# Transformer block with forgetting attention, mLSTM and gated feed-forward

A Trainium2 kernel in raw Bass, and a series of changes to it. Each change is traced through the code, then its result is given.

The kernel runs one block for 1024 tokens of width 1024 by giving each engine its own program. SP loads weight units into a three-slot ring. ACT and another engine split each unit into high and low parts, counted by `w_hi` and `w_lo`, and PE multiplies them. In the `PAIRS` loop PE, ACT and DVE walk the list `fox_steps`, which mixes dense projections with the attention of two heads, and the `ML_STEPS` loop walks `ml_steps` in the same way. In the `PAIRS` loop PSUM banks 0 and 1 take projections, banks 2 to 5 norm means and scores, bank 6 transposes and bank 7 attention outputs. Order between engines comes from explicit semaphore counts, and in the loops most of them grow with the loop index.

## The inputs

The reference program's inputs, by name, type and shape:

~~~text
x: float32 [1, 1024, 1024]
g_mix: float32 [1, 1024]
w_in: float32 [1, 1024, 5648]
b_fox_f: float32 [1, 8]
g_q_fox: float32 [1, 64]
g_k_fox: float32 [1, 64]
conv_w: float32 [1, 4, 1024]
conv_b: float32 [1, 1024]
b_mlstm_i: float32 [1, 4]
b_mlstm_f: float32 [1, 4]
g_mlstm_h: float32 [1, 512]
w_fox_out: float32 [1, 512, 1024]
w_mlstm_out: float32 [1, 512, 1024]
w_o: float32 [1, 1024, 1024]
g_ffn: float32 [1, 1024]
w_gate: float32 [1, 1024, 2816]
w_up: float32 [1, 1024, 2816]
w_down: float32 [1, 2816, 1024]
~~~

## The kernel

This version passes the check below. Parts that the changes do not touch are left out, as marked.

~~~python
from contextlib import ExitStack
import numpy as np
import concourse.bass as bass
from concourse import mybir
F32 = mybir.dt.float32
F32R = mybir.dt.float32r
BF16 = mybir.dt.bfloat16
ACT = mybir.ActivationFunctionType
ALU = mybir.AluOpType
AX_X = mybir.AxisListType.X
P = 128
SEQ = 1024
D_MODEL = 1024
KT = D_MODEL // P
TT = SEQ // P
HALF = SEQ // 2
FOX_HEADS, FOX_DIM = 8, 64
FOX_WIDTH = FOX_HEADS * FOX_DIM
PAIRS = FOX_HEADS // 2
ML_HEADS, ML_DIM = 4, 128
ML_WIDTH = ML_HEADS * ML_DIM
CHUNK = 128
CHUNKS = SEQ // CHUNK
TAPS = 4
D_FF = 2816
FT = D_FF // P
EPS = 1e-6
MASKED = -1e30
LOWEST = -3e38
COL = {}
# ... lines 31 to 36 left out
IN_WIDTH = _at
ROW_FA, ROW_IB, ROW_FB = 0, 32, 64
GATE_ROWS = ROW_FB + ML_HEADS
RING = 3
U_GATES = 0
U_VALUES = 1
U_FOX = U_VALUES + 8
FOX_UNITS = 6
U_ML = U_FOX + PAIRS * FOX_UNITS
ML_UNITS = 3
ML_STEPS = CHUNKS // 2
U_MERGE = U_ML + ML_STEPS * ML_UNITS
U_FFN = U_MERGE + 2 * KT
U_END = U_FFN + 3 * FT
assert U_FOX % RING == 0 and FOX_UNITS % RING == 0 and ML_UNITS % RING == 0 and U_MERGE % RING == 0
G_IN_FOX = PAIRS
N_TAPS_COLS = TAPS + 1
N_CONST = 13
def raw_count(n, rounds):
    return n // RING + (1 if n % RING else 0) + rounds
def ml_stores(q, j):
    before = 4 + 2 * PAIRS
    return before + 2 * q + (j == 2) if j % 2 == 0 else before + q
TURN_GAP, VALUES_GAP = 3, 6
ATTEND_AFTER = 20
def fox_schedule():
    def half(j, h):
        return ([("unit", j)] if h == 0 else []) + [("dense", j, h, a, a + 1) for a in range(24)] + [("half", j, h)]
    def then(j, h, x, xh):
        steps = half(j, h)
        return steps[:7] + [("norm", x, xh)] + steps[7:] + [("parts", x, xh)]
    head = half(0, 0) + then(0, 1, 0, 0) + then(1, 0, 0, 1) + then(1, 1, 1, 0) + then(2, 0, 1, 1)
    rest = half(2, 1) + [e for j in (3, 4, 5) for h in (0, 1) for e in half(j, h)]
    steps = 2 * TT
    attend, gap = [[("scores", 0), ("exp", 0), ("scores", 1), ("exp", 1)]], [0]
    for s in range(steps):
        group = [("turn", s, 0)]
        if s + 2 < steps:
            group.append(("scores", s + 2))
        if s // 2 >= 4:
            if s + 2 >= steps:
                attend.append(group)
                gap.append(TURN_GAP)
                group = []
            group.append(("turn", s, 1))
        if s + 2 < steps:
            group.append(("exp", s + 2))
        attend += [group, [("values", s)]]
        gap += [TURN_GAP, VALUES_GAP if s // 2 >= 4 else TURN_GAP + 1]
    n_mm = sum(e[0] == "dense" for e in rest)
    out, seen, used, later = [], 0, 0, []
    for e in rest:
        if e[0] == "dense":
            while used < len(attend) and sum(gap[:used + 1]) * (n_mm - ATTEND_AFTER) <= (seen - ATTEND_AFTER) * sum(gap):
                out += attend[used]
                used += 1
            while later and seen >= later[0][0]:
                out.append(later.pop(0)[1])
            seen += 1
        out.append(e)
        if e[0] == "half" and e[1] in (2, 3) and e[2] == 1:
            later += [(seen + 5 * n, ("conv", e[1], n)) for n in range(TAPS)] + [(seen + 21, ("silu", e[1]))]
    assert not later
    return head + out + [x for a in attend[used:] for x in a]
def ml_schedule():
    steps = [("kq", 0), ("num", 0), ("state", 0), ("kq", 1), ("out", 0), ("num", 1), ("flip", 0), ("state", 1),
             ("out", 1), ("flip", 1)]
    at = [0, 18, 34, 54, 58, 74, 84, 90, 104, 138]
    out, seen = [], 0
    for j in range(ML_UNITS):
        for h in (0, 1):
            if h == 0:
                out.append(("unit", j))
            for a in range(24):
                while at and at[0] <= seen:
                    out.append(steps.pop(0))
                    at.pop(0)
                out.append(("dense", j, h, a, a + 1))
                seen += 1
            out.append(("half", j, h))
    return out + steps
def turn_fill(s, part):
    i = s // 2
    return (s if i < 4 else 8 + 2 * (s - 8)) + part
FILLS = turn_fill(2 * TT - 1, 1) + 1
ML_STEP_COUNT = {"kq": 5, "num": 7, "state": 4, "out": 7, "flip": 1}
ML_SETUP = 3
ML_OFFSET = {}
ML_V_STEPS = 0
# ... lines 126 to 129 left out
Y_BANKS = (4, 5, 7, 6, 2, 3, 4, 5)
X_START = 16
DOWN_START = 16
def ml_at(q, kind, c, steps):
    return ML_SETUP + ML_V_STEPS * q + ML_OFFSET[kind, c] + steps
def hybrid_block(nc, x, g_mix, w_in, b_fox_f, g_q_fox, g_k_fox, conv_w, conv_b, b_mlstm_i, b_mlstm_f,
# ... lines 136 to 139 left out
    d_qk = nc.dram_tensor("d_qk", (2 * ML_HEADS, P, SEQ), F32, kind="Internal").ap()
    d_v = nc.dram_tensor("d_v", (TT, P, ML_WIDTH), F32, kind="Internal").ap()
    d_ob = nc.dram_tensor("d_ob", (ML_HEADS, P, SEQ), F32, kind="Internal").ap()
    d_g = nc.dram_tensor("d_g", (2 * KT, P, SEQ), F32, kind="Internal").ap()
    d_c = nc.dram_tensor("d_c", (4, FOX_HEADS, SEQ), F32R, kind="Internal").ap()
    d_m = nc.dram_tensor("d_m", (2, ML_HEADS, SEQ), F32, kind="Internal").ap()
    x_tiles = x[0].rearrange("(t p) d -> t p d", p=P)
    out_tiles = out[0].rearrange("(t p) d -> t p d", p=P)
    def w_cols(w, col, n=P):
        return w.rearrange("(k p) n -> p k n", p=P)[:, :, bass.ds(col, n)]
    with ExitStack() as ctx:
        def sb(name, shape, dt=F32, where=ctx):
            return where.enter_context(nc.sbuf_tensor(name, shape, dt))
        def sem(name):
            return ctx.enter_context(nc.semaphore(name))
# ... lines 155 to 177 left out
        def chunk_buffers(n, where):
            return (sb(f"qc{n}", [P, ML_HEADS, CHUNK], where=where), sb(f"kc{n}", [P, ML_HEADS, CHUNK], where=where),
                    sb(f"vc{n}", [P, ML_HEADS, ML_DIM + 1], where=where),
                    sb(f"m_rows{n}", [P, 2, ML_HEADS, CHUNK], where=where),
                    sb(f"oc{n}", [P, ML_HEADS, CHUNK], where=where))
# ... lines 183 to 186 left out
        with ExitStack() as gates:
            V = sb("V", [P, TT, FOX_WIDTH], where=gates)
# ... lines 189 to 198 left out
        with ExitStack() as mid:
            sb("fox_V", [P, TT, FOX_WIDTH], where=mid)
            QHL = sb("QHL", [P, 2, SEQ], F32R, where=mid)
            KHH = sb("KHH", [P, 2, SEQ], F32R, where=mid)
            Y = sb("Y", [P, TT, FOX_WIDTH], where=mid)
            QHC = sb("QHC", [P, 2, SEQ], F32R, where=mid)
            KLC = sb("KLC", [P, 2, SEQ], F32R, where=mid)
        with ExitStack() as mlo:
            sb("ml_before_", [P, 6, 2 * SEQ], where=mlo)
            YB = sb("YB", [P, ML_HEADS, SEQ], where=mlo)
        with ExitStack() as mlp:
            chunk1 = chunk_buffers(1, mlp)
            state = sb("state", [P, ML_HEADS, ML_DIM + 1], where=mlp)
            HN = sb("HN", [P, ML_WIDTH], where=mlp)
        with ExitStack() as late:
            X = sb("X", [P, TT, D_MODEL], where=late)
            scale = sb("scale", [P, TT, P], where=late)
            dump = sb("dump", [P, 4, D_MODEL], where=late)
        big = ctx.enter_context(nc.sbuf_tensor("big_region", [P, 2 * TT * D_MODEL], F32))
        with ExitStack() as fox:
            stage = sb("stage", [P, 2, SEQ], where=fox)
            sq = sb("sq", [P, HALF], where=fox)
            root = sb("root", [P, HALF], where=fox)
            prob = sb("prob", [P, 2, SEQ], where=fox)
            probT = sb("probT", [P, TT, P], where=fox)
            qk_raw = sb("qk_raw", [P, 2, SEQ], where=fox)
            conv_in = sb("conv_in", [P, TAPS - 1 + SEQ], where=fox)
            conv_acc = sb("conv_acc", [P, SEQ], where=fox)
        with ExitStack() as gates2:
            sb("gates_before_", [P, 3, SEQ], where=gates2)
            c_parts = sb("c_parts", [FOX_HEADS, 4, SEQ], F32R, where=gates2)
        with ExitStack() as mlt:
            sb("ml_stage_", [P, 2, SEQ], where=mlt)
            decay = sb("decay", [P, ML_HEADS, CHUNK], where=mlt)
            qs = sb("qs", [P, ML_HEADS, CHUNK], where=mlt)
            sw = sb("sw", [P, ML_HEADS, CHUNK], where=mlt)
            kw = sb("kw", [P, ML_HEADS, ML_DIM], where=mlt)
            hb = sb("hb", [P, ML_HEADS, ML_DIM], where=mlt)
# ... lines 237 to 244 left out
        PS = ctx.enter_context(nc.psum_tensor("PS", [P, 8, HALF], F32))
        def score_row(s):
            bank = 2 + 2 * (s % 2)
            return PS[:, bank:bank + 2, :].rearrange("p b n -> p (b n)")[:, 0:(s // 2 + 1) * P]
# ... lines 249 to 321 left out
        def w_tile(parts, slot):
            return parts[:, slot, :].rearrange("p (k n) -> p k n", k=KT)
        def hi_lo(product, hi_a, lo_a, hi_b, lo_b, first, last):
            product(hi_a, hi_b, first, False)
            product(hi_a, lo_b, False, False)
            return product(lo_a, hi_b, False, last)
        block = ctx.enter_context(nc.Block())
        @block.tensor
        def _(pe):
            def product(dst):
                return lambda a, b, start, stop: pe.matmul(dst, a, b, start=start, stop=stop)
            def dense(bank, slot, half, a, b):
                tokens = slice(half * HALF, (half + 1) * HALF)
                hi, lo = w_tile(W_hi, slot), w_tile(W_lo, slot)
                for n in range(a, b):
                    k, part = divmod(n, 3)
                    w = (hi, hi, lo)[part][:, k, :]
                    act = (actT_hi, actT_lo, actT_hi)[part][:, k, tokens]
                    last = pe.matmul(PS[:, bank, :], w, act, start=n == 0, stop=n == 23)
                return last
            def norm_turn(round_, h, tiles, src, scales):
                for k in tiles:
                    if k >= 4:
                        pe.wait_ge(act_lo, 4 * KT * round_ + h * KT + k - 3)
                    for j in range(4):
                        t = 4 * h + j
                        last = pe.matmul(PS[:, 4 * h + k % 4, j * P:(j + 1) * P], src[:, t, k * P:(k + 1) * P],
                                         scales[:, t, :], start=True, stop=True)
                    last.then_inc(turned, 1)
# ... lines 351 to 354 left out
            pe.wait_ge(act_lo, KT)
            pe.wait_ge(w_lo, 1)
            dense(0, 0, 0, 0, 24).then_inc(gate_mm, 1)
            norm_turn(0, 1, range(4, KT), X0, scale0)
# ... lines 359 to 370 left out
            for b in range(2):
                for u in range(4):
                    n = U_VALUES + 4 * b + u
                    slot = n % RING
                    pe.wait_ge(w_lo, n + 1)
                    for t in range(TT):
                        if u == 0 and b == 0 and t < 2:
# ... lines 378 to 398 left out
            with pe.Fori(0, PAIRS) as p:
                for step in fox_steps:
                    kind, *at = step
                    if kind == "unit":
                        j, = at
                        pe.wait_ge(w_lo, U_FOX + FOX_UNITS * p + j + 1)
                    elif kind == "dense":
                        j, h, a, b = at
                        if a == 0:
                            pe.wait_ge(tile_out, 2 * FOX_UNITS * p + 2 * j + h + 1)
                        last = dense(h, j % RING, h, a, b)
                        if b == 24:
                            last.then_inc(tile_mm, 1)
                    elif kind == "norm":
                        q_or_k, h = at
                        pe.wait_ge(val_out, 2 * TT)
                        pe.wait_ge(sq_set, 4 * p + 2 * q_or_k + h + 1)
                        pe.matmul(PS[:, 2 + 2 * q_or_k + h, :], head_mean[:], sq[:], start=True,
                                  stop=True).then_inc(mean_mm, 1)
                    elif kind == "scores":
                        s, = at
                        i, hd = divmod(s, 2)
                        length = (i + 1) * P
                        if s == 0:
                            pe.wait_ge(qk_set, 8 * p + 8)
                            pe.wait_ge(qk_hi, 16 * (p + 1))
                            pe.wait_ge(c_in[0], 32 * (p + 1))
                            pe.wait_ge(c_in[1], 32 * (p + 1))
                        if s >= 2:
                            pe.wait_ge(prob_set, 2 * TT * p + s - 1)
                        rows = slice(0, (FOX_DIM + 4, P)[hd])
                        passes = ((QHL[:, hd, i * P:(i + 1) * P], KHH[:, hd, :]),
                                  (QHC[rows, hd, i * P:(i + 1) * P], KLC[rows, hd, :]))
                        bank = 2 + 2 * (s % 2)
                        for part in range(0, length, HALF):
# ... lines 434 to 457 left out
                    elif kind == "values":
                        s, = at
                        i, hd = divmod(s, 2)
                        pe.wait_ge(probT_set[0], 2 * TT * p + s + 1)
                        if i >= 4:
                            pe.wait_ge(probT_set[1], TT * p + s - 7)
                        if s:
                            pe.wait_ge(y_set, 2 * TT * p + s)
                        for b in range(i + 1):
                            head = bass.ds(p * P + hd * FOX_DIM, FOX_DIM)
                            last = pe.matmul(PS[:, 7, 0:FOX_DIM], probT[:, b, :], V[:, b, head],
                                             start=b == 0, stop=b == i)
                        last.then_inc(y_mm, 1)
            pe.wait_ge(ml_v, ML_SETUP)
            with pe.Fori(0, ML_STEPS) as q:
                for step in ml_steps:
                    kind, *at = step
                    if kind == "unit":
                        j, = at
                        pe.wait_ge(w_lo, U_ML + ML_UNITS * q + j + 1)
                    elif kind == "dense":
                        j, h, a, b = at
# ... lines 480 to 531 left out
            def down(slot, a_slot, tile, groups):
                for g in groups:
                    t, c = divmod(g, 2)
                    pe.wait_ge(x_add, X_START + 16 * tile + g - 3)
                    tok, cols = slice(t * P, (t + 1) * P), slice(c * 512, (c + 1) * 512)
                    last = hi_lo(product(PS[:, 4 + g % 4, :]), A_hi[:, a_slot, tok], A_lo[:, a_slot, tok],
                                 W_hi[:, slot, cols], W_lo[:, slot, cols], True, True)
                    last.then_inc(down_mm, 1)
            def ready(n, tile, halves=2):
                pe.wait_ge(w_lo, n + 1)
                pe.wait_ge(a_lo, 2 * tile + halves)
            def branches(m, n, slot, down_unit, down_slot, a_slot):
                pe.wait_ge(w_lo, n + 1)
                hi, lo = w_tile(W_hi, slot), w_tile(W_lo, slot)
                for b in range(2):
                    if b:
                        ready(down_unit, m - 1)
                    for h in range(2):
                        tokens = slice(h * HALF, (h + 1) * HALF)
                        pe.wait_ge(mix_v, 6 * (m - 1) + (1, 2, 3, 5)[2 * b + h])
                        for i in range(4):
# ... lines 553 to 557 left out
                            if b:
                                g = 8 * h + 2 * i
                                down(down_slot, a_slot, m - 1, (g, g + 1))
            pe.wait_ge(w_lo, U_MERGE + 1)
            pe.wait_ge(tile_out, 2 + 2 * (U_MERGE - U_FOX))
            hi, lo = w_tile(W_hi, 0), w_tile(W_lo, 0)
            for b in range(2):
# ... lines 565 to 626 left out
        def _(act):
            def split(n, rounds=0):
                slot = n % RING
                act.wait_ge(w_raw[slot], 16 * raw_count(n, rounds))
                act.activation(W_hi[:, slot, :], W_raw[:, slot, :], ACT.Copy).then_inc(w_hi, 1)
# ... lines 632 to 642 left out
            def norm_hi(round_, h, tiles):
                for k in tiles:
                    act.wait_ge(turned, 3 * KT * round_ + h * KT + k + 1)
                    act.activation(actT_hi[:, k, h * HALF:(h + 1) * HALF], PS[:, 4 * h + k % 4, :], ACT.Copy,
                                   scale=g_cols[:, round_, k:k + 1]).then_inc(act_hi, 1)
# ... lines 648 to 651 left out
            act.wait_ge(gate_raw, 48)
            act.activation(W_hi[:, 0, :], W_raw[:, 0, :], ACT.Copy).then_inc(w_hi, 1)
            act.wait_ge(gains_in, 32)
            norm_hi(0, 0, range(KT))
# ... lines 656 to 685 left out
            for t in range(TT):
                act.wait_ge(val_mm, TT + t + 1)
                if t >= 2:
                    act.wait_ge(stored[t % 2], 16 * (t // 2))
                act.activation(stage[:, t % 2, 0:ML_WIDTH], PS[:, t, :], ACT.Copy).then_inc(val_out, 1)
            act.wait_ge(rows_out, 48)
            with act.Fori(0, PAIRS) as p:
                for step in fox_steps:
                    kind, *at = step
                    if kind == "unit":
                        j, = at
                        act.wait_ge(tile_mm, 2 + 2 * FOX_UNITS * p + 2 * j)
                        split(U_FOX + j + 2, FOX_UNITS // RING * p)
                    elif kind == "half":
# ... lines 700 to 714 left out
                        else:
                            if h == 0:
                                act.wait_ge(stored[j % 2], 16 * (4 + 2 * p + 1))
                            act.wait_ge(tile_mm, n + 3)
                            act.activation(stage[:, j % 2, tokens], PS[:, h, :], ACT.Tanh,
# ... lines 720 to 727 left out
                    elif kind == "parts":
# ... lines 729 to 732 left out
                        for dst, to, frm in ((QHL, upper, upper), (QHL, lower, lower), (QHC, upper, upper),
# ... lines 734 to 736 left out
                            act.activation(dst[to, int(frm is lower), tokens], qk_raw[frm, x_, tokens],
                                           ACT.Copy).then_inc(qk_hi, 1)
                    elif kind == "silu":
                        j, = at
                        act.wait_ge(stored[j % 2], 16 * (4 + 2 * p))
                        act.wait_ge(conv_step, 4 * (2 * p + j - 2) + 4)
                        act.activation(stage[:, j % 2, :], conv_acc[:], ACT.Tanh, scale=0.5).then_inc(tanh_set, 1)
                    elif kind == "turn" and at[1] == 0:
                        s = at[0]
                        n = min(4, s // 2 + 1)
                        if s:
                            act.wait_ge(y_mm, 2 * TT * p + s)
                        act.wait_ge(prob_turn, FILLS * p + turn_fill(s, 0) + 1)
                        act.activation(probT[:, 0:n, :].rearrange("p b q -> p (b q)"), PS[:, 6, 0:n * P],
                                       ACT.Copy).then_inc(probT_set[0], 1)
                    elif kind == "exp":
                        s, = at
                        length = (s // 2 + 1) * P
                        if s >= 2:
                            act.wait_ge(prob_turn, FILLS * p + turn_fill(s - 2, int((s - 2) // 2 >= 4)) + 1)
                            act.wait_ge(rinv_set, 2 * TT * p + s - 1)
                        act.wait_ge(nmax_set, 2 * TT * p + s + 1)
                        act.activation(prob[:, s % 2, 0:length], score_row(s), ACT.Exp, bias=nmax[:, s % 2:s % 2 + 1],
                                       accum_out=psumrow[:, s % 2:s % 2 + 1]).then_inc(prob_set, 1)
            with act.Fori(0, ML_STEPS) as q:
                for step in ml_steps:
                    kind, *at = step
                    if kind == "unit":
                        j, = at
                        act.wait_ge(tile_mm, 2 + 2 * FOX_UNITS * PAIRS + 2 * ML_UNITS * q + 2 * j)
                        split(U_ML + j + 2, ML_UNITS // RING * q)
                    elif kind == "half":
                        j, h = at
                        n = 2 * FOX_UNITS * PAIRS + 2 * ML_UNITS * q + 2 * j + h
                        if h == 0:
                            act.wait_ge(stored[j % 2], 16 * ml_stores(q, j))
                        act.wait_ge(tile_mm, n + 3)
                        act.activation(stage[:, j % 2, h * HALF:(h + 1) * HALF], PS[:, h, :], ACT.Tanh,
# ... lines 775 to 784 left out
            for b in range(2):
# ... lines 786 to 795 left out
                if b == 0:
                    act.wait_ge(tile_mm, 2 + 2 * (U_MERGE - U_FOX))
                    split(U_MERGE + 2)
                    act.wait_ge(ml_v, ML_SETUP + ML_STEPS * ML_V_STEPS)
            def merge_hi(m, a_slot, h):
                act.wait_ge(mix_v, 6 * m + 4 + 2 * h)
                act.activation(A_hi[:, a_slot, h * HALF:(h + 1) * HALF], sg[:, 0, h * HALF:(h + 1) * HALF],
                               ACT.Copy).then_inc(a_hi, 1)
            act.wait_ge(stored[0], 16 * ml_stores(ML_STEPS, 0))
            act.wait_ge(stored[1], 16 * ml_stores(ML_STEPS, 1))
            merge_hi(0, 0, 0)
            merge_hi(0, 0, 1)
# ... lines 808 to 824 left out
            def added(t):
                act.wait_ge(x_add, X_START + 16 * (KT - 1) + 2 * t + 2)
# ... lines 827 to 831 left out
            def gate_tanh(m, h):
                act.wait_ge(gu_mm, 4 * m + h + 1)
                act.activation(sg[:, 0, h * HALF:(h + 1) * HALF], PS[:, h, :], ACT.Tanh,
                               scale=0.5).then_inc(tanh_g, 1)
            def glu_hi(m, h, a_slot):
                act.wait_ge(glu_b, 2 * m + h + 1)
                act.activation(A_hi[:, a_slot, h * HALF:(h + 1) * HALF], sg[:, 1, h * HALF:(h + 1) * HALF],
                               ACT.Copy).then_inc(a_hi, 1)
# ... lines 840 to 863 left out
        def _(dve):
            def split(n, rounds=0):
                slot = n % RING
                dve.wait_ge(w_hi, n + RING * rounds + 1)
                dve.tensor_tensor(W_lo[:, slot, :], W_raw[:, slot, :], W_hi[:, slot, :].bitcast(F32),
                                  ALU.subtract).then_inc(w_lo, 1)
            def scale_diagonals(round_, h, scales):
                dve.wait_ge(rooted, 2 * round_ + h + 1)
                dve.reciprocal(stat[:, 2, 4 * h:4 * h + 4], stat[:, 1, 4 * h:4 * h + 4]).then_inc(scaled, 1)
                dve.wait_ge(scaled, 10 * round_ + 5 * h + 1)
                for t in range(4 * h, 4 * h + 4):
                    dve.tensor_scalar(scales[:, t, :], ident[:], stat[:, 2, t:t + 1], None,
                                      ALU.mult).then_inc(scaled, 1)
            def norm_lo(round_, h, tiles):
                for k in tiles:
                    tokens = slice(h * HALF, (h + 1) * HALF)
                    dve.wait_ge(act_hi, 4 * KT * round_ + h * KT + k + 1)
                    dve.scalar_tensor_tensor(actT_lo[:, k, tokens], PS[:, 4 * h + k % 4, :],
                                             g_cols[:, round_, k:k + 1], actT_hi[:, k, tokens].bitcast(F32),
                                             ALU.mult, ALU.subtract).then_inc(act_lo, 1)
# ... lines 884 to 887 left out
            for hd in range(2):
                at = slice(hd * FOX_DIM, (hd + 1) * FOX_DIM)
                dve.memset(head_mean[at, at], 1.0 / FOX_DIM).then_inc(cols_set, 1)
            dve.wait_ge(const_set, 8)
            scale_diagonals(0, 0, scale0)
# ... lines 893 to 895 left out
            dve.wait_ge(const_in, 16 * N_CONST)
            dve.tensor_scalar(g_qk[:, 0:1], g_qk[:, 0:1], FOX_DIM ** -0.5, None, ALU.mult).then_inc(cols_set, 1)
            dve.tensor_scalar(g_ml[:], g_ml[:], 0.5, None, ALU.mult).then_inc(cols_set, 1)
            ml = slice(ROW_FB, ROW_FB + ML_HEADS)
# ... lines 900 to 909 left out
            dve.memset(starts, 0.0).then_inc(gate_v, 1)
            dve.wait_ge(w_lo, RING)
            split(3)
            dve.wait_ge(gate_a, 4)
# ... lines 914 to 920 left out
            def ends(row):
                return row.rearrange("p (c t) -> p c t", t=CHUNK)[:, 0:CHUNKS - 1, CHUNK - 1]
# ... lines 923 to 947 left out
            for i, rows_of in enumerate((QHC, KLC)):
                whole = rows_of[:].bitcast(F32)
                dve.memset(whole[FOX_DIM:FOX_DIM + 4, 0, :], 1.0).then_inc(ones_set, 1)
                dve.memset(whole[0:FOX_DIM, 1, :], 0.0).then_inc(ones_set, 1)
                dve.wait_ge(ones_set, 3 * i + 2)
                dve.memset(whole[0:4, 1, :], 1.0).then_inc(ones_set, 1)
            with dve.Fori(0, PAIRS) as p:
                for step in fox_steps:
                    kind, *at = step
                    if kind == "unit":
                        j, = at
                        split(U_FOX + j + 2, FOX_UNITS // RING * p)
                    elif kind == "half":
                        j, h = at
                        n = 2 * FOX_UNITS * p + 2 * j + h
                        if h == 0 or j < 4:
                            continue
                        dve.wait_ge(tile_out, n + 3)
                        if j == 4:
                            dve.tensor_scalar(stage[:, j % 2, :], stage[:, j % 2, :], 1.0, g_ml[:, bass.ds(p, 1)],
                                              ALU.add, ALU.mult).then_inc(tile_set, 1)
                        else:
                            dve.tensor_scalar(stage[:, j % 2, :], stage[:, j % 2, :], 0.5, 0.5, ALU.mult,
                                              ALU.add).then_inc(tile_set, 1)
                    elif kind == "conv":
# ... lines 973 to 975 left out
                        if n == 0:
                            dve.wait_ge(tile_out, 2 * FOX_UNITS * p + 2 * j + 4)
                            dve.tensor_scalar(conv_acc[:], conv_in[:, tap:tap + SEQ], taps[:, tile, tap].opt(),
                                              taps[:, tile, TAPS].opt(), ALU.mult, ALU.add).then_inc(conv_step, 1)
# ... lines 980 to 992 left out
                    elif kind == "parts":
                        x_, h = at
                        tokens = slice(h * HALF, (h + 1) * HALF)
                        for hd in range(2):
# ... lines 997 to 999 left out
                            dst = KLC[rows, hd, tokens] if x_ else QHL[other, hd, tokens]
                            dve.wait_ge(qk_hi, 16 * p + 8 * x_ + 4 * h + hd + 1)
                            dve.tensor_tensor(dst, qk_raw[rows, x_, tokens], hi,
                                              ALU.subtract).then_inc(qk_set, 1)
                    elif kind == "silu":
                        j, = at
# ... lines 1006 to 1013 left out
                    elif kind == "scores":
                        s, = at
                        dve.wait_ge(score_mm, 2 * TT * p + s + 2)
                        dve.tensor_reduce(nmax[:, s % 2:s % 2 + 1], score_row(s), AX_X, ALU.max,
                                          negate=True).then_inc(nmax_set, 1)
                    elif kind == "turn":
                        s, part = at
                        n = s // 2 + 1 - 4
                        if part == 0:
                            dve.wait_ge(prob_set, 2 * TT * p + s + 1)
                            dve.reciprocal(rinv[:, s % 2:s % 2 + 1],
                                           psumrow[:, s % 2:s % 2 + 1]).then_inc(rinv_set, 1)
                        else:
                            dve.wait_ge(y_mm, 2 * TT * p + s)
                            dve.wait_ge(prob_turn, FILLS * p + turn_fill(s, 1) + 1)
                            dve.tensor_copy(probT[:, 4:4 + n, :].rearrange("p b q -> p (b q)"),
                                            PS[:, 6, 0:n * P]).then_inc(probT_set[1], 1)
                    elif kind == "values":
                        s, = at
                        i, hd = divmod(s, 2)
                        n = 2 * TT * p + s
                        dve.wait_ge(rinv_set, n + 1)
                        dve.wait_ge(y_mm, n + 1)
                        dve.tensor_scalar(Y[:, i, bass.ds(p * P + hd * FOX_DIM, FOX_DIM)], PS[:, 7, 0:FOX_DIM],
                                          rinv[:, hd:hd + 1], None, ALU.mult).then_inc(y_set, 1)
            for c in range(2):
                dve.memset(vc[c][:, :, ML_DIM:ML_DIM + 1], 1.0).then_inc(ml_v, 1)
            dve.memset(state[:].rearrange("p h n -> p (h n)"), 0.0).then_inc(ml_v, 1)
            with dve.Fori(0, ML_STEPS) as q:
                for step in ml_steps:
                    kind, *at = step
                    if kind == "unit":
                        j, = at
                        split(U_ML + j + 2, ML_UNITS // RING * q)
                        continue
                    if kind == "half":
                        j, h = at
                        if h:
                            dve.wait_ge(tile_out, 2 * FOX_UNITS * PAIRS + 2 * ML_UNITS * q + 2 * j + h + 3)
                            dve.tensor_scalar(stage[:, j % 2, :], stage[:, j % 2, :], 0.5, 0.5, ALU.mult,
                                              ALU.add).then_inc(tile_set, 1)
# ... lines 1055 to 1059 left out
                    def step_done(n, kind=kind, c=c):
                        dve.wait_ge(ml_v, ml_at(q, kind, c, n))
                    def by_head(cols):
                        return cols.unsqueeze(2).to_broadcast([P, ML_HEADS, CHUNK])
# ... lines 1064 to 1131 left out
            def piece_lo(b, h, i):
                n = 4 * h + i
                tokens = slice(h * HALF, (h + 1) * HALF)
                src = YB[:, i, tokens] if b else PS[:, Y_BANKS[n], :]
                dve.wait_ge(act_hi, 2 * KT + 8 * b + n + 1)
                dve.tensor_tensor(actT_lo[:, 4 * b + i, tokens], src, actT_hi[:, 4 * b + i, tokens].bitcast(F32),
                                  ALU.subtract).then_inc(act_lo, 1)
            def add_down(tile, groups=range(16)):
                for g in groups:
                    t, c = divmod(g, 2)
                    cols = slice(c * 512, (c + 1) * 512)
                    dve.wait_ge(x_add, X_START + 16 * (tile - 1) + g + 1)
                    dve.wait_ge(down_mm, DOWN_START + 16 * tile + g + 1)
                    dve.tensor_tensor(X[:, t, cols], X[:, t, cols], PS[:, 4 + g % 4, :],
                                      ALU.add).then_inc(x_add, 1)
            def a_lo_part(tile, h, a_slot, src):
                tokens = slice(h * HALF, (h + 1) * HALF)
                dve.wait_ge(a_hi, 2 * tile + h + 1)
                dve.tensor_tensor(A_lo[:, a_slot, tokens], sg[:, src, tokens],
                                  A_hi[:, a_slot, tokens].bitcast(F32), ALU.subtract).then_inc(a_lo, 1)
            def mix_fox(m):
                dve.wait_ge(g_in[0], 16 * (m + 1))
                for h in range(2):
                    tokens = slice(h * HALF, (h + 1) * HALF)
                    dve.wait_ge(br_mm, 4 * m + h + 1)
                    dve.tensor_tensor(sg[:, 0, tokens], PS[:, h, :], sg[:, 0, tokens], ALU.mult).then_inc(mix_v, 1)
            def mix_ml(m, h):
                tokens = slice(h * HALF, (h + 1) * HALF)
                dve.wait_ge(g_in[1], 16 * (m + 1))
                dve.wait_ge(br_mm, 4 * m + h + 3)
                dve.tensor_tensor(sg[:, 1, tokens], PS[:, 2 + h, :], sg[:, 1, tokens], ALU.mult).then_inc(mix_v, 1)
                dve.wait_ge(mix_v, 6 * m + 3 + 2 * h)
                dve.tensor_tensor(sg[:, 0, tokens], sg[:, 0, tokens], sg[:, 1, tokens], ALU.add).then_inc(mix_v, 1)
# ... lines 1165 to 1200 left out
            def glu_gate(m, h):
                tokens = slice(h * HALF, (h + 1) * HALF)
                dve.wait_ge(tanh_g, 2 * m + h + 1)
                dve.scalar_tensor_tensor(sg[:, 0, tokens], sg[:, 0, tokens], 1.0, PS[:, h, :], ALU.add,
                                         ALU.mult).then_inc(glu_a, 1)
            def glu_up(m, h):
                tokens = slice(h * HALF, (h + 1) * HALF)
                dve.wait_ge(glu_a, 2 * m + h + 1)
                dve.wait_ge(gu_mm, 4 * m + h + 3)
                dve.scalar_tensor_tensor(sg[:, 1, tokens], sg[:, 0, tokens], 0.5, PS[:, 2 + h, :], ALU.mult,
                                         ALU.mult).then_inc(glu_b, 1)
# ... lines 1212 to 1239 left out
        def _(sp):
# ... lines 1241 to 1248 left out
            def load(n, slot, src, free=True):
                if free:
                    sp.wait_ge(w_lo, n - 2)
                sp.dma_start(w_tile(W_raw, slot), src).then_inc(w_raw[slot], 16)
            for b, name in enumerate(("va", "vb")):
                for u in range(4):
                    n = U_VALUES + 4 * b + u
                    if n >= RING:
                        sp.wait_ge(w_lo, n - 2)
                    src = w_in[2 * u * P:2 * (u + 1) * P, COL[name]:COL[name] + 512]
                    sp.dma_start(W_raw[:, n % RING, :].rearrange("p (k n) -> p k n", k=2),
# ... lines 1260 to 1267 left out
            def load_branches(n, slot, m):
                sp.wait_ge(w_lo, n - 2)
                raw = w_tile(W_raw, slot)
                sp.dma_start(raw[:, 0:4, :], w_cols(w_fox_out, P * m)).then_inc(w_first, 16)
                sp.wait_ge(w_first, 16 * (m + 1))
                sp.dma_start(raw[:, 4:8, :], w_cols(w_mlstm_out, P * m)).then_inc(w_raw[slot], 16)
            def load_rows(n, slot, w, tile):
                sp.wait_ge(w_lo, n - 2)
                sp.dma_start(W_raw[:, slot, :],
                             w.rearrange("(k p) n -> k p n", p=P)[bass.ds(tile, 1)].rearrange("a p n -> (a p) n"))\
                    .then_inc(w_raw[slot], 16)
# ... lines 1279 to 1310 left out
        def _(pool):
            def wait(signal, count):
                pool.wait_ge(signal, count)
                pool.sem_inc(transfer_due, 1)
# ... lines 1315 to 1328 left out
            for i, g in enumerate((g_mix, g_ffn)):
                pool.dma_start(g_cols[:, i, :], g[0].rearrange("(k p) -> p k", p=P),
                               allow_slow_non_contiguous=True).then_inc(gains_in, 16)
            pool.wait_ge(gate_zero, 2)
            consts = (
                [(gate_bias[row:row + n, :], b[0].rearrange("(p a) -> p a", a=1))
                 for row, b, n in ((ROW_FA, b_fox_f, FOX_HEADS), (ROW_IB, b_mlstm_i, ML_HEADS),
                                   (ROW_FB, b_mlstm_f, ML_HEADS))]
                + [(g_qk[hd * FOX_DIM:(hd + 1) * FOX_DIM, i:i + 1], g[0].rearrange("(p a) -> p a", a=1))
                   for i, g in enumerate((g_q_fox, g_k_fox)) for hd in range(2)]
                + [(g_ml[:], g_mlstm_h[0].rearrange("(k p) -> p k", p=P))]
                + [(taps[:, :, tap], conv_w[tap].rearrange("(k p) -> p k", p=P)) for tap in range(TAPS)]
                + [(taps[:, :, TAPS], conv_b[0].rearrange("(k p) -> p k", p=P))])
            assert len(consts) == N_CONST
            for dst, src in consts:
                pool.dma_start(dst, src, allow_slow_non_contiguous=True).then_inc(const_in, 16)
            def split(n):
                slot = n % RING
                pool.wait_ge(w_hi, n + 1)
                pool.tensor_tensor(W_lo[:, slot, :], W_raw[:, slot, :], W_hi[:, slot, :].bitcast(F32),
                                   ALU.subtract).then_inc(w_lo, 1)
            for n in range(RING):
                split(n)
            rows = slice(ROW_FB, ROW_FB + ML_HEADS)
            pool.wait_ge(gate_a, 8)
            pool.wait_ge(gate_v, 18)
            for dst, src in ((d_c.rearrange("k h n -> h k n"), c_parts[:]),
                             (d_m[0], negs[rows, :]), (d_m[1], wi_em[rows, 0, :])):
                pool.dma_start(dst, src).then_inc(rows_out, 16)
            for t in range(TT):
                pool.wait_ge(val_out, TT + t + 1)
                pool.dma_start(d_v[t], stage[:, t % 2, 0:ML_WIDTH]).then_inc(stored[t % 2], 16)
            def store(dst, slot):
                pool.dma_start(dst, stage[:, slot, :]).then_inc(stored[slot], 16)
            def one(d, at):
                return d[bass.ds(at, 1)].rearrange("a p n -> (a p) n")
            pool.wait_ge(rows_out, 48)
            pool.wait_ge(ones_set, 6)
            def load_c(p):
                wait(score_mm, 2 * TT * p + 1)
                for hd, q_row in enumerate((FOX_DIM, 0)):
                    for i, rows_of in enumerate((QHC, KLC)):
                        rows = slice(q_row + 2 * i, q_row + 2 * i + 2)
                        pool.dma_start(rows_of[rows, hd:hd + 1, :],
                                       d_c[2 * i:2 * i + 2, bass.ds(2 * p + hd, 1), :]).then_inc(c_in[i], 16)
            def store_tile(p, n):
                wait(tile_set, 4 * p + n + 1)
                store(one((d_qk, d_qk, d_ob, d_g)[n], p + ML_HEADS if n == 1 else p), n % 2)
            def load_chunk(n, c):
                tok = bass.ds(CHUNK * n, CHUNK)
                for i in range(2):
                    pool.dma_start(m_rows[c][:, i, :, :], d_m[i, :, tok].partition_broadcast(P))\
                        .then_inc(chunk_in[3 + i][c], 16)
                pool.dma_start(qc[c][:], d_qk[0:ML_HEADS, :, tok].rearrange("h p t -> p h t"))\
                    .then_inc(chunk_in[0][c], 16)
                pool.dma_start(kc[c][:], d_qk[ML_HEADS:2 * ML_HEADS, :, tok].rearrange("h p t -> p h t"))\
                    .then_inc(chunk_in[1][c], 16)
                pool.dma_start(vc[c][:, :, 0:ML_DIM],
                               one(d_v, n).rearrange("p (h n) -> p h n", h=ML_HEADS)).then_inc(chunk_in[2][c], 16)
            def load_o(n, c):
                pool.dma_start(oc[c][:], d_ob[:, :, bass.ds(CHUNK * n, CHUNK)].rearrange("h p t -> p h t"))\
                    .then_inc(chunk_in[5][c], 16)
            with pool.Fori(0, PAIRS - 1) as p:
                load_c(p)
                for n in range(4):
                    store_tile(p, n)
            load_c(PAIRS - 1)
            store_tile(PAIRS - 1, 0)
            store_tile(PAIRS - 1, 1)
            pool.wait_ge(stored[0], 16 * (4 + 2 * PAIRS - 1))
            pool.wait_ge(stored[1], 16 * (4 + 2 * PAIRS - 1))
            load_chunk(0, 0)
            store_tile(PAIRS - 1, 2)
            store_tile(PAIRS - 1, 3)
            pool.wait_ge(stored[0], 16 * (4 + 2 * PAIRS))
            load_o(0, 0)
            pool.wait_ge(ml_v, ML_SETUP)
            load_chunk(1, 1)
            load_o(1, 1)
            def ml_stage(q, more):
                for step in ml_steps:
                    kind, *at = step
                    if kind == "half" and at[1] == 1:
                        j = at[0]
                        wait(tile_set, 4 * PAIRS + ML_UNITS * q + j + 1)
                        store(one(d_g, G_IN_FOX + ML_UNITS * q + j), j % 2)
                    elif kind == "out" and more:
# ... lines 1416 to 1418 left out
                    elif kind == "flip":
# ... lines 1420 to 1423 left out
                        elif c == 0:
                            pool.wait_ge(stored[0], 16 * ml_stores(ML_STEPS - 1, 0))
                            pool.wait_ge(stored[1], 16 * ml_stores(ML_STEPS - 1, 1))
                            load_g(0)
            def load_g(m):
                for i in range(2):
                    pool.dma_start(sg[:, i, :], one(d_g, m + KT * i)).then_inc(g_in[i], 16)
            with pool.Fori(0, ML_STEPS - 1) as q:
                ml_stage(q, True)
            ml_stage(ML_STEPS - 1, False)
            pool.wait_ge(stored[0], 16 * ml_stores(ML_STEPS, 0))
            pool.wait_ge(stored[1], 16 * ml_stores(ML_STEPS, 1))
            with pool.Fori(1, KT) as m:
                wait(a_lo, 2 * m)
# ... lines 1438 to 1440 left out
_INS = ["x", "g_mix", "w_in", "b_fox_f", "g_q_fox", "g_k_fox", "conv_w", "conv_b", "b_mlstm_i", "b_mlstm_f",
        "g_mlstm_h", "w_fox_out", "w_mlstm_out", "w_o", "g_ffn", "w_gate", "w_up", "w_down"]
def kernel(**inputs):
# ... lines 1444 to 1447 left out
    for name in _INS:
        a = np.ascontiguousarray(inputs[name])
        arrays[f"in_{name}"] = a
        args.append(nc.dram_tensor(f"in_{name}", a.shape, F32, kind="ExternalInput").ap())
    out = nc.dram_tensor("out", (1, SEQ, D_MODEL), F32, kind="ExternalOutput").ap()
# ... lines 1453 to 1456 left out
~~~

## The check

Each version is built for the chip and then run in the instruction-level simulator with its race detector on. The run must end, and the outputs must be finite and agree with the reference within bounds. A version can fail by a data race (a PSUM bank conflict among them), a semaphore race, a deadlock, NaN or inf, wrong values, a read of memory that it has not written, or a refusal by the build. The simulator fills memory that was never written with NaN and refuses most reads of bytes that still belong to an earlier tile.

## Change 1, to the kernel above

This one passes the check and is taken as given; a later change starts from it.

~~~diff
--- before.py
+++ after.py
@@ -57,7 +57,7 @@
 def ml_stores(q, j):
     before = 4 + 2 * PAIRS
     return before + 2 * q + (j == 2) if j % 2 == 0 else before + q
-TURN_GAP, VALUES_GAP = 3, 6
+TURN_GAP, VALUES_GAP = 3, 4
 ATTEND_AFTER = 20
 def fox_schedule():
     def half(j, h):
@@ -224,6 +224,10 @@
             qk_raw = sb("qk_raw", [P, 2, SEQ], where=fox)
             conv_in = sb("conv_in", [P, TAPS - 1 + SEQ], where=fox)
             conv_acc = sb("conv_acc", [P, SEQ], where=fox)
+        with ExitStack() as fox2:
+            sb("fox_before_", [P, 2, SEQ], where=fox2)
+            probT_odd = sb("probT_odd", [P, TT, P], where=fox2)
+        probT = (probT, probT_odd)
         with ExitStack() as gates2:
             sb("gates_before_", [P, 3, SEQ], where=gates2)
             c_parts = sb("c_parts", [FOX_HEADS, 4, SEQ], F32R, where=gates2)
@@ -465,7 +469,7 @@
                             pe.wait_ge(y_set, 2 * TT * p + s)
                         for b in range(i + 1):
                             head = bass.ds(p * P + hd * FOX_DIM, FOX_DIM)
-                            last = pe.matmul(PS[:, 7, 0:FOX_DIM], probT[:, b, :], V[:, b, head],
+                            last = pe.matmul(PS[:, 7, 0:FOX_DIM], probT[s % 2][:, b, :], V[:, b, head],
                                              start=b == 0, stop=b == i)
                         last.then_inc(y_mm, 1)
             pe.wait_ge(ml_v, ML_SETUP)
@@ -744,10 +748,10 @@
                     elif kind == "turn" and at[1] == 0:
                         s = at[0]
                         n = min(4, s // 2 + 1)
-                        if s:
-                            act.wait_ge(y_mm, 2 * TT * p + s)
+                        if s >= 2:
+                            act.wait_ge(y_mm, 2 * TT * p + s - 1)
                         act.wait_ge(prob_turn, FILLS * p + turn_fill(s, 0) + 1)
-                        act.activation(probT[:, 0:n, :].rearrange("p b q -> p (b q)"), PS[:, 6, 0:n * P],
+                        act.activation(probT[s % 2][:, 0:n, :].rearrange("p b q -> p (b q)"), PS[:, 6, 0:n * P],
                                        ACT.Copy).then_inc(probT_set[0], 1)
                     elif kind == "exp":
                         s, = at
@@ -1020,13 +1024,15 @@
                         s, part = at
                         n = s // 2 + 1 - 4
                         if part == 0:
+                            if s >= 2:
+                                dve.wait_ge(y_set, 2 * TT * p + s - 1)
                             dve.wait_ge(prob_set, 2 * TT * p + s + 1)
                             dve.reciprocal(rinv[:, s % 2:s % 2 + 1],
                                            psumrow[:, s % 2:s % 2 + 1]).then_inc(rinv_set, 1)
                         else:
-                            dve.wait_ge(y_mm, 2 * TT * p + s)
+                            dve.wait_ge(y_mm, 2 * TT * p + s - 1)
                             dve.wait_ge(prob_turn, FILLS * p + turn_fill(s, 1) + 1)
-                            dve.tensor_copy(probT[:, 4:4 + n, :].rearrange("p b q -> p (b q)"),
+                            dve.tensor_copy(probT[s % 2][:, 4:4 + n, :].rearrange("p b q -> p (b q)"),
                                             PS[:, 6, 0:n * P]).then_inc(probT_set[1], 1)
                     elif kind == "values":
                         s, = at
~~~

## Change 2, on top of change 1

~~~diff
--- before.py
+++ after.py
@@ -69,20 +69,14 @@
     rest = half(2, 1) + [e for j in (3, 4, 5) for h in (0, 1) for e in half(j, h)]
     steps = 2 * TT
     attend, gap = [[("scores", 0), ("exp", 0), ("scores", 1), ("exp", 1)]], [0]
-    for s in range(steps):
-        group = [("turn", s, 0)]
-        if s + 2 < steps:
-            group.append(("scores", s + 2))
-        if s // 2 >= 4:
-            if s + 2 >= steps:
-                attend.append(group)
-                gap.append(TURN_GAP)
-                group = []
-            group.append(("turn", s, 1))
-        if s + 2 < steps:
-            group.append(("exp", s + 2))
-        attend += [group, [("values", s)]]
-        gap += [TURN_GAP, VALUES_GAP if s // 2 >= 4 else TURN_GAP + 1]
+    for s in range(steps + 1):
+        if s < steps:
+            attend.append([("turn", s, 0)] + ([("scores", s + 2)] if s + 2 < steps else []))
+            gap.append(TURN_GAP)
+        group = ([("turn", s, 1)] if 4 <= s // 2 < TT else []) + ([("exp", s + 2)] if s + 2 < steps else []) \
+            + ([("values", s - 1)] if s else [])
+        attend.append(group)
+        gap.append(VALUES_GAP if s // 2 >= 4 else TURN_GAP)
     n_mm = sum(e[0] == "dense" for e in rest)
     out, seen, used, later = [], 0, 0, []
     for e in rest:
~~~

This change reorders `fox_schedule` so that `values` of step s - 1 is issued after the turns of step s, the scores and exp of step s + 2. Two things are to be checked: whether every wait in the new order is met by increments that no engine has queued behind that wait, and whether `rinv` and both `probT` buffers keep their contents until the delayed `values` has used them, and `psumrow` until the reciprocal has read it.

With `values` taken out, both lists give one order: `turn` s part 0, `scores` s + 2, `turn` s part 1, `exp` s + 2. Only waits on `y_mm` and `y_set`, which `values` raises, can come to look forward. At `turn` s, ACT and DVE wait for `2 * TT * p + s - 1`, which means `values` 0 to s - 2. Iteration s - 1 emits `values` s - 2, ahead of that turn. PE's `values` s waits for `y_set` of 16p + s, raised by `values` s - 1 one iteration earlier. Iteration 16 emits only `values` 15, so all sixteen appear once and none of these waits looks forward.

`exp` s + 2 rewrites `psumrow` column s % 2 once `rinv_set` reaches 16p + s + 1, when the reciprocal of step s has read it. `turn` s + 2 rewrites `rinv` column s % 2 once `y_set` reaches 16p + s + 1, which counts DVE's `values` s. It refills `probT[s % 2]` once `y_mm` reaches 16p + s + 1, which counts PE's `values` s. `values` 15 is the round's last attention entry in both lists, so the step into the next round is unchanged. Each delayed `values` still finds its own operands.

Verdict: it passes the check.

Result: the version passed the check.

## Change 3, on top of change 2

~~~diff
--- before.py
+++ after.py
@@ -57,8 +57,9 @@
 def ml_stores(q, j):
     before = 4 + 2 * PAIRS
     return before + 2 * q + (j == 2) if j % 2 == 0 else before + q
-TURN_GAP, VALUES_GAP = 3, 4
-ATTEND_AFTER = 20
+EARLY_GAP = 6
+TURN_GAP, VALUES_GAP = 4, 5
+ATTEND_AFTER = 12
 def fox_schedule():
     def half(j, h):
         return ([("unit", j)] if h == 0 else []) + [("dense", j, h, a, a + 1) for a in range(24)] + [("half", j, h)]
@@ -68,15 +69,16 @@
     head = half(0, 0) + then(0, 1, 0, 0) + then(1, 0, 0, 1) + then(1, 1, 1, 0) + then(2, 0, 1, 1)
     rest = half(2, 1) + [e for j in (3, 4, 5) for h in (0, 1) for e in half(j, h)]
     steps = 2 * TT
-    attend, gap = [[("scores", 0), ("exp", 0), ("scores", 1), ("exp", 1)]], [0]
+    start = [("scores", 0), ("exp", 0), ("scores", 1), ("exp", 1)]
+    attend, gap = [], []
     for s in range(steps + 1):
         if s < steps:
             attend.append([("turn", s, 0)] + ([("scores", s + 2)] if s + 2 < steps else []))
-            gap.append(TURN_GAP)
+            gap.append(TURN_GAP if s // 2 >= 4 else EARLY_GAP)
         group = ([("turn", s, 1)] if 4 <= s // 2 < TT else []) + ([("exp", s + 2)] if s + 2 < steps else []) \
             + ([("values", s - 1)] if s else [])
         attend.append(group)
-        gap.append(VALUES_GAP if s // 2 >= 4 else TURN_GAP)
+        gap.append(VALUES_GAP if s // 2 >= 4 else EARLY_GAP)
     n_mm = sum(e[0] == "dense" for e in rest)
     out, seen, used, later = [], 0, 0, []
     for e in rest:
@@ -91,7 +93,7 @@
         if e[0] == "half" and e[1] in (2, 3) and e[2] == 1:
             later += [(seen + 5 * n, ("conv", e[1], n)) for n in range(TAPS)] + [(seen + 21, ("silu", e[1]))]
     assert not later
-    return head + out + [x for a in attend[used:] for x in a]
+    return head[:-1] + start + head[-1:] + out + [x for a in attend[used:] for x in a]
 def ml_schedule():
     steps = [("kq", 0), ("num", 0), ("state", 0), ("kq", 1), ("out", 0), ("num", 1), ("flip", 0), ("state", 1),
              ("out", 1), ("flip", 1)]
@@ -417,9 +419,11 @@
                         s, = at
                         i, hd = divmod(s, 2)
                         length = (i + 1) * P
+                        if s in (0, TT):
+                            h = s // TT
+                            pe.wait_ge(qk_hi, 16 * p + 12 + 4 * h)
+                            pe.wait_ge(qk_set, 8 * p + 6 + 2 * h)
                         if s == 0:
-                            pe.wait_ge(qk_set, 8 * p + 8)
-                            pe.wait_ge(qk_hi, 16 * (p + 1))
                             pe.wait_ge(c_in[0], 32 * (p + 1))
                             pe.wait_ge(c_in[1], 32 * (p + 1))
                         if s >= 2:
@@ -952,10 +956,7 @@
             with dve.Fori(0, PAIRS) as p:
                 for step in fox_steps:
                     kind, *at = step
-                    if kind == "unit":
-                        j, = at
-                        split(U_FOX + j + 2, FOX_UNITS // RING * p)
-                    elif kind == "half":
+                    if kind == "half":
                         j, h = at
                         n = 2 * FOX_UNITS * p + 2 * j + h
                         if h == 0 or j < 4:
@@ -1036,6 +1037,7 @@
                         dve.wait_ge(y_mm, n + 1)
                         dve.tensor_scalar(Y[:, i, bass.ds(p * P + hd * FOX_DIM, FOX_DIM)], PS[:, 7, 0:FOX_DIM],
                                           rinv[:, hd:hd + 1], None, ALU.mult).then_inc(y_set, 1)
+            dve.wait_ge(w_lo, U_ML + 2)
             for c in range(2):
                 dve.memset(vc[c][:, :, ML_DIM:ML_DIM + 1], 1.0).then_inc(ml_v, 1)
             dve.memset(state[:].rearrange("p h n -> p (h n)"), 0.0).then_inc(ml_v, 1)
@@ -1342,9 +1344,9 @@
             assert len(consts) == N_CONST
             for dst, src in consts:
                 pool.dma_start(dst, src, allow_slow_non_contiguous=True).then_inc(const_in, 16)
-            def split(n):
+            def split(n, rounds=0):
                 slot = n % RING
-                pool.wait_ge(w_hi, n + 1)
+                pool.wait_ge(w_hi, n + RING * rounds + 1)
                 pool.tensor_tensor(W_lo[:, slot, :], W_raw[:, slot, :], W_hi[:, slot, :].bitcast(F32),
                                    ALU.subtract).then_inc(w_lo, 1)
             for n in range(RING):
@@ -1388,18 +1390,27 @@
             def load_o(n, c):
                 pool.dma_start(oc[c][:], d_ob[:, :, bass.ds(CHUNK * n, CHUNK)].rearrange("h p t -> p h t"))\
                     .then_inc(chunk_in[5][c], 16)
+            def fox_pair(p, last):
+                load_c(p)
+                for step in fox_steps:
+                    kind, *at = step
+                    if kind == "unit":
+                        j, = at
+                        split(U_FOX + j + 2, FOX_UNITS // RING * p)
+                    elif kind == "silu":
+                        j, = at
+                        store_tile(p, j - 2)
+                    elif kind == "half" and at[0] >= 4 and at[1] == 1:
+                        j = at[0]
+                        if last and j == 4:
+                            pool.wait_ge(stored[0], 16 * (4 + 2 * PAIRS - 1))
+                            pool.wait_ge(stored[1], 16 * (4 + 2 * PAIRS - 1))
+                            load_chunk(0, 0)
+                        store_tile(p, j - 2)
+            pool.wait_ge(w_lo, U_FOX + 2)
             with pool.Fori(0, PAIRS - 1) as p:
-                load_c(p)
-                for n in range(4):
-                    store_tile(p, n)
-            load_c(PAIRS - 1)
-            store_tile(PAIRS - 1, 0)
-            store_tile(PAIRS - 1, 1)
-            pool.wait_ge(stored[0], 16 * (4 + 2 * PAIRS - 1))
-            pool.wait_ge(stored[1], 16 * (4 + 2 * PAIRS - 1))
-            load_chunk(0, 0)
-            store_tile(PAIRS - 1, 2)
-            store_tile(PAIRS - 1, 3)
+                fox_pair(p, False)
+            fox_pair(PAIRS - 1, True)
             pool.wait_ge(stored[0], 16 * (4 + 2 * PAIRS))
             load_o(0, 0)
             pool.wait_ge(ml_v, ML_SETUP)
~~~

This change moves the fox-loop splits from DVE to Pool, interleaves Pool's stores with them, starts scores before the last `parts`, alters the gaps and adds `w_lo` waits at the handovers. Two things are to be checked: whether increments of `w_lo` by Pool and DVE stay ordered at both handovers, and whether scores before step `TT` read only what the lowered `qk_hi` and `qk_set` counts cover.

`w_lo` rises by one per unit. The fox loop's first split is unit `U_FOX + 2` = 11, so units 0 to 10 make eleven increments before it, and `pool.wait_ge(w_lo, U_FOX + 2)` waits for all of them. DVE's loop no longer splits. Pool's 24 splits, units 11 to 34, bring the count to 35. `dve.wait_ge(w_lo, U_ML + 2)` asks for 33 + 2 = 35, and DVE's first split behind it is unit 35. The two engines' increments never mix. Pool's own wait on `ml_v` stands behind `fox_pair(PAIRS - 1, True)`, so DVE's wait closes no circle. Pool's store at `silu` j or `half` j needs the projection of the round's unit j, which Pool split two `unit` entries earlier.

The `parts` entries run (0,0), (0,1), (1,0), (1,1), each adding four to `qk_hi` and two to `qk_set`. Counts 16p + 12 and 8p + 6 cover all queries and key tokens 0 to 511. Step s needs (s // 2 + 1) * 128 keys, at most 512 for s below `TT` = 8. Step 8 waits for 16p + 16 and 8p + 8. Meanwhile the last `parts` writes only key tokens 512 to 1023, which no early step reads.

Verdict: it passes the check.

Result: the version passed the check.

## Change 4, on top of change 2

~~~diff
--- before.py
+++ after.py
@@ -57,8 +57,9 @@
 def ml_stores(q, j):
     before = 4 + 2 * PAIRS
     return before + 2 * q + (j == 2) if j % 2 == 0 else before + q
-TURN_GAP, VALUES_GAP = 3, 4
-ATTEND_AFTER = 20
+EARLY_GAP = 6
+TURN_GAP, VALUES_GAP = 4, 5
+ATTEND_AFTER = 12
 def fox_schedule():
     def half(j, h):
         return ([("unit", j)] if h == 0 else []) + [("dense", j, h, a, a + 1) for a in range(24)] + [("half", j, h)]
@@ -68,15 +69,16 @@
     head = half(0, 0) + then(0, 1, 0, 0) + then(1, 0, 0, 1) + then(1, 1, 1, 0) + then(2, 0, 1, 1)
     rest = half(2, 1) + [e for j in (3, 4, 5) for h in (0, 1) for e in half(j, h)]
     steps = 2 * TT
-    attend, gap = [[("scores", 0), ("exp", 0), ("scores", 1), ("exp", 1)]], [0]
+    start = [("scores", 0), ("exp", 0), ("scores", 1), ("exp", 1)]
+    attend, gap = [], []
     for s in range(steps + 1):
         if s < steps:
             attend.append([("turn", s, 0)] + ([("scores", s + 2)] if s + 2 < steps else []))
-            gap.append(TURN_GAP)
+            gap.append(TURN_GAP if s // 2 >= 4 else EARLY_GAP)
         group = ([("turn", s, 1)] if 4 <= s // 2 < TT else []) + ([("exp", s + 2)] if s + 2 < steps else []) \
             + ([("values", s - 1)] if s else [])
         attend.append(group)
-        gap.append(VALUES_GAP if s // 2 >= 4 else TURN_GAP)
+        gap.append(VALUES_GAP if s // 2 >= 4 else EARLY_GAP)
     n_mm = sum(e[0] == "dense" for e in rest)
     out, seen, used, later = [], 0, 0, []
     for e in rest:
@@ -91,7 +93,7 @@
         if e[0] == "half" and e[1] in (2, 3) and e[2] == 1:
             later += [(seen + 5 * n, ("conv", e[1], n)) for n in range(TAPS)] + [(seen + 21, ("silu", e[1]))]
     assert not later
-    return head + out + [x for a in attend[used:] for x in a]
+    return head[:-1] + start + head[-1:] + out + [x for a in attend[used:] for x in a]
 def ml_schedule():
     steps = [("kq", 0), ("num", 0), ("state", 0), ("kq", 1), ("out", 0), ("num", 1), ("flip", 0), ("state", 1),
              ("out", 1), ("flip", 1)]
@@ -417,9 +419,11 @@
                         s, = at
                         i, hd = divmod(s, 2)
                         length = (i + 1) * P
+                        if s in (0, TT):
+                            h = s // TT
+                            pe.wait_ge(qk_hi, 16 * p + 12 + 4 * h)
+                            pe.wait_ge(qk_set, 8 * p + 6 + 2 * h)
                         if s == 0:
-                            pe.wait_ge(qk_set, 8 * p + 8)
-                            pe.wait_ge(qk_hi, 16 * (p + 1))
                             pe.wait_ge(c_in[0], 32 * (p + 1))
                             pe.wait_ge(c_in[1], 32 * (p + 1))
                         if s >= 2:
@@ -952,10 +956,7 @@
             with dve.Fori(0, PAIRS) as p:
                 for step in fox_steps:
                     kind, *at = step
-                    if kind == "unit":
-                        j, = at
-                        split(U_FOX + j + 2, FOX_UNITS // RING * p)
-                    elif kind == "half":
+                    if kind == "half":
                         j, h = at
                         n = 2 * FOX_UNITS * p + 2 * j + h
                         if h == 0 or j < 4:
@@ -1342,9 +1343,9 @@
             assert len(consts) == N_CONST
             for dst, src in consts:
                 pool.dma_start(dst, src, allow_slow_non_contiguous=True).then_inc(const_in, 16)
-            def split(n):
+            def split(n, rounds=0):
                 slot = n % RING
-                pool.wait_ge(w_hi, n + 1)
+                pool.wait_ge(w_hi, n + RING * rounds + 1)
                 pool.tensor_tensor(W_lo[:, slot, :], W_raw[:, slot, :], W_hi[:, slot, :].bitcast(F32),
                                    ALU.subtract).then_inc(w_lo, 1)
             for n in range(RING):
@@ -1388,18 +1389,27 @@
             def load_o(n, c):
                 pool.dma_start(oc[c][:], d_ob[:, :, bass.ds(CHUNK * n, CHUNK)].rearrange("h p t -> p h t"))\
                     .then_inc(chunk_in[5][c], 16)
+            def fox_pair(p, last):
+                load_c(p)
+                for step in fox_steps:
+                    kind, *at = step
+                    if kind == "unit":
+                        j, = at
+                        split(U_FOX + j + 2, FOX_UNITS // RING * p)
+                    elif kind == "silu":
+                        j, = at
+                        store_tile(p, j - 2)
+                    elif kind == "half" and at[0] >= 4 and at[1] == 1:
+                        j = at[0]
+                        if last and j == 4:
+                            pool.wait_ge(stored[0], 16 * (4 + 2 * PAIRS - 1))
+                            pool.wait_ge(stored[1], 16 * (4 + 2 * PAIRS - 1))
+                            load_chunk(0, 0)
+                        store_tile(p, j - 2)
+            pool.wait_ge(w_lo, U_FOX + 2)
             with pool.Fori(0, PAIRS - 1) as p:
-                load_c(p)
-                for n in range(4):
-                    store_tile(p, n)
-            load_c(PAIRS - 1)
-            store_tile(PAIRS - 1, 0)
-            store_tile(PAIRS - 1, 1)
-            pool.wait_ge(stored[0], 16 * (4 + 2 * PAIRS - 1))
-            pool.wait_ge(stored[1], 16 * (4 + 2 * PAIRS - 1))
-            load_chunk(0, 0)
-            store_tile(PAIRS - 1, 2)
-            store_tile(PAIRS - 1, 3)
+                fox_pair(p, False)
+            fox_pair(PAIRS - 1, True)
             pool.wait_ge(stored[0], 16 * (4 + 2 * PAIRS))
             load_o(0, 0)
             pool.wait_ge(ml_v, ML_SETUP)
~~~

This change moves the fox-loop splits from DVE to Pool, with a `w_lo` wait before Pool's loop, interleaves Pool's stores, starts scores before the last `parts` and alters the gaps. Two things are to be checked: whether scores before step `TT` read only what the lowered `qk_hi` and `qk_set` counts cover, and whether Pool's last `w_lo` increments are ordered before DVE's first in the `ML_STEPS` loop.

A step s needs (s // 2 + 1) * 128 keys, at most 512 for s below `TT` = 8. Each of the four `parts` adds four to `qk_hi` and two to `qk_set`, keys of the second half last. Counts 16p + 12 and 8p + 6 therefore cover all queries and keys 0 to 511, and step 8 waits for the rest. This place holds.

Pool now splits units 11 to 34, and DVE's first split in the `ML_STEPS` loop is unit `U_ML + 2` = 35. Its only wait is `w_hi` of 36. ACT raises that after `w_raw[2]` and `tile_mm` of 50, and PE's last fox unit waits for `w_lo` of just 33. Pool's stores signal `stored`, not a finished split.

So with `w_lo` at 33 and Pool still reading `W_raw` slot 0 for unit 33, DVE's increment can make 34. SP's `sp.wait_ge(w_lo, n - 2)` for unit 36 asks for 34 and then overwrites slot 0. PE's wait for unit 33, also 34, can pass too. The count no longer says which split finished.

Verdict: it fails with a semaphore race.

Result: the version failed with a semaphore race.

~~~text
SemaphoreRace: DVE (I-4874) increments semaphore 120:w_lo from 35 to 36 and is not ordered after SP (I-7040)'s wait for it >= 34, which can be met by Pool (I-6686) (incremented it to 34) and also by this update: on hardware the wait may pass after either.
~~~

## Change 5, to the kernel above

~~~diff
--- before.py
+++ after.py
@@ -1020,6 +1020,8 @@
                         s, part = at
                         n = s // 2 + 1 - 4
                         if part == 0:
+                            if s >= 2:
+                                dve.wait_ge(y_set, 2 * TT * p + s - 1)
                             dve.wait_ge(prob_set, 2 * TT * p + s + 1)
                             dve.reciprocal(rinv[:, s % 2:s % 2 + 1],
                                            psumrow[:, s % 2:s % 2 + 1]).then_inc(rinv_set, 1)
~~~

This change makes DVE wait on `y_set` before the reciprocal that writes `rinv` in part 0 of each turn from step 2 on. Two things are to be checked: whether the `values` steps that raise `y_set` to that count precede the wait in DVE's own order, and whether the count `2 * TT * p + s - 1` matches the increments of `y_set` in every round of the `PAIRS` loop.

For step s the list holds `turn` s part 0, then the scores of step s + 2 if there is one, from s = 8 on `turn` s part 1, then the exp of step s + 2 if there is one, and last `values` s. DVE therefore reaches `turn` s with `values` s - 1 and s - 2 already issued. The wait asks for `2 * TT * p + s - 1`, which counts `values` 0 to s - 2. DVE's `values` s - 2 itself waits for `rinv_set` and `y_mm` of 16p + s - 1. PE raises that `y_mm` after `probT_set` and `y_set` counts of step s - 2 and before. None of these needs the reciprocal of step s, so the wait closes no circle.

`y_set` is raised at one place, DVE's `values`, once per step. A round has `2 * TT` = 16 steps, so round p starts from 16p. At s = 2 the wait is 16p + 1, and at s = 15 it is 16p + 14, two below the round's final count. Steps 0 and 1 carry no such wait. PE's `pe.wait_ge(y_set, 2 * TT * p + s)` counts on the same base. In all four rounds the new wait asks for an instruction that DVE has already issued.

Verdict: it passes the check.

Result: the version passed the check.
